# A change to a kernel

A Trainium2 kernel in raw Bass. Each change is traced through the code before it is run; then its result is given, and at the end why.

## The inputs

From the reference program:

~~~python
D_MODEL = 2048
BATCH = 1
SEQ = 256
DEPTH = 1
CHUNK = 64
N_MEM = 256
RMS_EPS = 1e-6
RW_HEADS = 16
RW_HEAD_DIM = 64
RW_WIDTH = RW_HEADS * RW_HEAD_DIM
RW_DECAY_LORA = 64
RW_AAA_LORA = 64
RW_GATE_LORA = 160
RW_GN_EPS = 64e-5
RW_COLS = 3 * RW_WIDTH + RW_DECAY_LORA + RW_AAA_LORA + RW_GATE_LORA
GDN_QK_HEADS = 4
GDN_V_HEADS = 8
GDN_HEAD_DIM = 128
GDN_QK_WIDTH = GDN_QK_HEADS * GDN_HEAD_DIM
GDN_V_WIDTH = GDN_V_HEADS * GDN_HEAD_DIM
GDN_CONV = 4
GDN_CONV_CH = 2 * GDN_QK_WIDTH + GDN_V_WIDTH
GDN_COLS = GDN_CONV_CH + GDN_V_WIDTH + 2 * GDN_V_HEADS
N_BRANCH = 2
BRANCH_WIDTH = 1024
GATE_COLS = N_BRANCH * D_MODEL
IN_COLS = RW_COLS + GDN_COLS + GATE_COLS
MEM_HEADS = 4
MEM_HEAD_DIM = D_MODEL // MEM_HEADS
D_FF = 5632
kernel_name = "rwkv7_gdn_macaron_hybrid"
~~~

The reference program's inputs, by name, type and shape:

~~~text
x: float32 [1, 256, 2048]
mem: float32 [1, 256, 2048]
ffn1_norm: float32 [1, 2048]
ffn1_w_gate: float32 [1, 2048, 5632]
ffn1_w_up: float32 [1, 2048, 5632]
ffn1_w_down: float32 [1, 5632, 2048]
mix_norm: float32 [1, 2048]
w_in: float32 [1, 2048, 10544]
rw_shift_mu: float32 [1, 3360]
rw_w0: float32 [1, 1024]
rw_w2: float32 [1, 64, 1024]
rw_a0: float32 [1, 1024]
rw_a2: float32 [1, 64, 1024]
rw_g2: float32 [1, 160, 1024]
rw_k_k: float32 [1, 1024]
rw_k_a: float32 [1, 1024]
rw_r_k: float32 [1, 16, 64]
rw_ln_w: float32 [1, 1024]
rw_ln_b: float32 [1, 1024]
gdn_conv_w: float32 [1, 4, 2048]
gdn_a_log: float32 [1, 8]
gdn_dt_bias: float32 [1, 8]
gdn_norm_w: float32 [1, 128]
w_lift: float32 [1, 2, 1024, 2048]
w_out: float32 [1, 2048, 2048]
mem_q_norm: float32 [1, 2048]
mem_kv_norm: float32 [1, 2048]
w_mq: float32 [1, 2048, 2048]
w_mk: float32 [1, 2048, 2048]
w_mv: float32 [1, 2048, 2048]
w_mo: float32 [1, 2048, 2048]
ffn2_norm: float32 [1, 2048]
ffn2_w_gate: float32 [1, 2048, 5632]
ffn2_w_up: float32 [1, 2048, 5632]
ffn2_w_down: float32 [1, 5632, 2048]
final_norm: float32 [2048]
~~~

## The kernel

This version passes the check below. Parts that the changes do not touch are left out, as marked.

~~~python
from contextlib import ExitStack
import concourse.bass as bass
from concourse import mybir
F32 = mybir.dt.float32
F32R = mybir.dt.float32r
ALU = mybir.AluOpType
ACT = mybir.ActivationFunctionType
AX_X = mybir.AxisListType.X
ds = bass.ds
P = 128
T = 256
TT = T // P
# ... lines 13 to 16 left out
CW = 512
# ... lines 18 to 20 left out
NDC = D // CW
# ... lines 22 to 40 left out
MH = 4
# ... lines 42 to 45 left out
PRM_LIST = [("ffn1_norm", KT), ("mix_norm", KT), ("mem_q_norm", KT), ("mem_kv_norm", KT), ("ffn2_norm", KT),
# ... lines 47 to 110 left out
def plan():
    prods, turns, nats = {}, {}, {}
    moved = {}
    state = dict(p=0, slot=0, t=0, s=0, n=0, d=0, freed=[0, 0])
    last = [None, None]
    def products(phase, n, nk, ups=None):
        out = []
        for c in range(n):
            k = nk[c % len(nk)]
            par = state["p"] % 2
            if ups is not None and c % 2 == 1:
                released = ("nat_ready", ups + c // 2 + 1)
            else:
                state["freed"][par] += 1
                released = (("pair_free0", "pair_free1")[par], state["freed"][par])
            out.append(dict(par=par, slot=state["slot"], ns=k // SK, free=last[par], released=released,
                            done=state["slot"] + k // SK))
            last[par] = released
# ... lines 129 to 131 left out
    def turned(phase, n, split=True, nat=True, by_pe=None):
        by_pe = n if by_pe is None else by_pe
        turns[phase], nats[phase], moved[phase] = (state["t"] - (n - by_pe), state["s"]), state["n"], state["d"]
# ... lines 135 to 140 left out
    def ffn(tag):
        turned(tag + "norm", NDC, nat=False, by_pe=NDC if tag == "f1" else 1)
        turned(tag + "act", NFC, by_pe=0)
        products(tag + "gu", 2 * NFC, [KT], ups=nats[tag + "act"])
# ... lines 145 to 158 left out
    turned("mk", NDC, False, nat=False, by_pe=0)
    turned("qnorm", NDC, by_pe=0)
# ... lines 161 to 164 left out
    return prods, turns, nats, moved
def build(nc, A):
    prods, turns, nats, moved = plan()
    with ExitStack() as ctx:
        sems = {}
        def sem(name):
            if name not in sems:
                sems[name] = ctx.enter_context(nc.semaphore(name))
            return sems[name]
        base = -(-nc.sbuf_base // 64) * 64
        ctx.enter_context(nc.sbuf_tensor("slab", [P, 207 * 256], F32))
# ... lines 176 to 211 left out
        pp = ctx.enter_context(nc.psum_tensor("pp", [P, 4, CW], F32))
        pa = ctx.enter_context(nc.psum_tensor("pa", [P, 4, T], F32))
        pb = ctx.enter_context(nc.psum_tensor("pb", [P, 4, T], F32))
        def pair(par):
            return pp[:, 2 * par:2 * par + 2, :]
# ... lines 217 to 258 left out
        def multiply_normed(pe, pr, free, tag, live, ahead, width=CW):
            t, s = turns[tag]
# ... lines 261 to 269 left out
        def multiply_slot(pe, pr, j, acts, i=0, width=CW, k0=0, kks=range(SK)):
# ... lines 271 to 274 left out
            for kk in kks:
                k = j * SK + kk
                first, final = k == 0, k == pr["ns"] * SK - 1
                for tt in range(TT):
                    tok = slice(tt * P, (tt + 1) * P)
                    out = pp[:, 2 * pr["par"] + tt, 0:width]
# ... lines 281 to 305 left out
        def spool_out(act, q, spool):
# ... lines 307 to 310 left out
            scaled_copy(act, spool, pr["par"]).then_inc(sem(pr["released"][0]), 1)
# ... lines 312 to 379 left out
        def x_take(dve, tag, gain, c):
            t, s = turns[tag]
            take(dve, t + c, s + c, PRM[gain] + 4 * c)
        def x_low(dve, tag, c):
            x_lo(dve, turns[tag][1] + c, xhi[:, 4 * c:4 * c + 4, :], xlo[:, 4 * c:4 * c + 4, :])
        def x_high(act, tag, c):
            x_hi(act, turns[tag][0] + c, xhi[:, 4 * c:4 * c + 4, :])
# ... lines 387 to 397 left out
                split_hi(act, pr["slot"], j, width=width)
            x_high(act, tag, NDC - 1)
            for j in range(EARLY, KT // SK):
                split_hi(act, pr["slot"], j, width=width)
            norm_root(act, q)
            act.wait_ge(rstd_ready, q + 1)
        def scaled_copy(act, dst, par):
            for tt in range(TT):
                op = nc.scalar.activation(dst[:, tt, :], pp[:, 2 * par + tt, :], ACT.Copy, scale=rstd[:, tt:tt + 1])
            return op
        def scaled_silu(act, dst, par):
            for tt in range(TT):
                op = nc.scalar.activation(dst[:, tt, :], pp[:, 2 * par + tt, :], ACT.Silu, scale=rstd[:, tt:tt + 1])
            return op
        def scaled_take(dve, dst, par, width=CW):
            for tt in range(TT):
                op = nc.vector.tensor_scalar(dst[:, tt, 0:width], pp[:, 2 * par + tt, 0:width], rstd[:, tt:tt + 1], None, ALU.mult)
            return op
        chain = {}
        def link(eng, ins):
            name = {dve_engine: "dve_chain", act_engine: "act_chain", pool_engine: "pool_chain"}[type(eng)]
            chain[name] = chain.get(name, 0) + 1
            ins.then_inc(sem(name), 1)
            eng.wait_ge(sem(name), chain[name])
        dve_engine, act_engine, pool_engine = type(nc.vector), type(nc.scalar), type(nc.gpsimd)
        def x_load(sp, c):
            cols = slice(c * CW, (c + 1) * CW)
            sp.dma_start(h[:, :, cols], A["x"][0].rearrange("(t p) d -> p t d", p=P)[:, :, cols]).then_inc(X_LOADED[c], 16)
        def ffn_load(sp, tag, w_gate, w_up, w_down):
            gu, dn = prods[tag + "gu"], prods[tag + "dn"]
            def chunk(i, beside=()):
                for m, w in enumerate((w_gate, w_up)):
                    for j in range(KT // SK):
                        for slot, c in beside if m == 0 else ():
                            if slot == j:
                                x_load(sp, c)
                        src = w[j * SK * P:(j + 1) * SK * P, ds(i * CW, CW)].rearrange("(k p) n -> p k n", p=P)
                        load_slot(sp, src, gu[m]["slot"], j, i)
            chunk(0, ((0, 0), (2, 1), (4, 2), (4, 3)) if tag == "f1" else ())
            with sp.Fori(1, NFC) as i:
                chunk(i)
            for c in range(NDC):
                for j in range(FT // SK):
                    src = w_down[j * SK * P:(j + 1) * SK * P, c * CW:(c + 1) * CW].rearrange("(k p) n -> p k n", p=P)
                    load_slot(sp, src, dn[c]["slot"], j)
        def ready_of(pr):
            return sem(pr["released"][0]), pr["released"][1]
        def turn_out(pool, d, s=None, dst=None):
            pool.wait_ge(sem("hid_turned"), d + 1)
            if d > 0:
                pool.wait_ge(sem("hid_moved"), 80 * d)
            nc.gpsimd.dma_start(hid_dram[:, :], hid_t[:, :, :, :].rearrange("p b m j -> p (b m j)")).then_inc(sem("hid_moved"), 16)
            pool.wait_ge(sem("hid_moved"), 80 * d + 16)
            if s is not None:
                pool.wait_ge(hi_ready, s)
                pool.wait_ge(x_ready, s)
            landing = xq if dst is None else dst
            for b in range(4):
# ... lines 456 to 466 stand in the diff
            by_tile = hid_t[:, :, :, :].rearrange("p b (k t) j -> p b k t j", t=TT)
            for tt in range(TT):
                op = nc.vector.transpose(by_tile[:, :, :, tt, :], src(tt).rearrange("p (k b j) -> p b k j", b=4, j=32))
            op.then_inc(sem("hid_turned"), 1)
        def nat_turn(dve, d, n):
            dve.wait_ge(nat_ready, n + 1)
            if d is not None:
                dve.wait_ge(sem("hid_moved"), 80 * (d - 1) + 16)
            nc.vector.transpose(hid_t[:, :, :, :], hid[:, :, :, :].rearrange("p k t (b j) -> p b (k t) j", b=4)).then_inc(sem("hid_turned"), 1)
        def h_turn(dve, tag, c, pr):
            dve.wait_ge(sem(pr["released"][0]), pr["released"][1])
            block_turn(dve, moved[tag] + c, lambda tt: h[:, tt, c * CW:(c + 1) * CW])
        def tile_of(part, kk):
            return part[:, kk, :].rearrange("p (t q j) -> p t q j", t=TT, q=4)
# ... lines 481 to 487 stand in the diff
            op.then_inc(hi_ready, 1)
        def moved_lo(dve, tag, c, dst_hi, dst_lo, gain):
            dve.wait_ge(hi_ready, turns[tag][1] + c + 1)
            for kk in range(4):
                at_ = PRM[gain] + 4 * c + kk
                for tt in range(TT):
                    op = nc.vector.scalar_tensor_tensor(tile_of(dst_lo, kk)[:, tt, :, :], landed(kk)[:, tt, :, :], prm[:, at_:at_ + 1],
                                                        tile_of(dst_hi, kk)[:, tt, :, :].bitcast(F32), ALU.mult, ALU.subtract)
            op.then_inc(x_ready, 1)
        def x_moved_hi(act, tag, c, gain):
            moved_hi(act, tag, c, xhi[:, 4 * c:4 * c + 4, :], gain)
        def x_moved_lo(dve, tag, c, gain):
            moved_lo(dve, tag, c, xhi[:, 4 * c:4 * c + 4, :], xlo[:, 4 * c:4 * c + 4, :], gain)
        def hidden_turns(pool, tag):
            for i in range(NFC):
                hidden_out(pool, tag, i)
        def by_token(part):
# ... lines 505 to 511 stand in the diff
            nc.vector.tensor_tensor(by_token(dst_lo), hidden, by_token(dst_hi).bitcast(F32), ALU.subtract).then_inc(x_ready, 1)
        def hidden_hi(act, tag, i, dst):
            act.wait_ge(sem("hid_moved"), 80 * (moved[tag + "act"] + i) + 80)
            nc.scalar.activation(by_token(dst), hidden, ACT.Copy).then_inc(hi_ready, 1)
        def hidden_lo(dve, tag, i, dst_hi, dst_lo):
            dve.wait_ge(hi_ready, turns[tag + "act"][1] + i + 1)
            nc.vector.tensor_tensor(by_token(dst_lo), hidden, by_token(dst_hi).bitcast(F32), ALU.subtract).then_inc(x_ready, 1)
        def ffn_pe(pe, tag):
            gu, dn = prods[tag + "gu"], prods[tag + "dn"]
            t0, s0 = turns[tag + "act"]
            n0 = nats[tag + "act"]
            if tag == "f1":
                live = [(X_LOADED[c], 16) for c in range(NDC)]
                multiply_normed(pe, gu[0], gu[0]["free"], "f1norm", live, 1)
                prm_turn(pe, 0)
                prm_turn(pe, 1)
            else:
                multiply_normed(pe, gu[0], gu[0]["free"], "f2norm", [ready_of(prods["mo"][3])], 2)
            multiply(pe, gu[1], gu[1]["free"], (xhi, xlo))
            with pe.Fori(1, NFC) as i:
                multiply(pe, gu[0], (gu[0]["released"][0], gu[0]["released"][1] + i - 1), (xhi, xlo), i)
                multiply(pe, gu[1], ("nat_ready", n0 + i), (xhi, xlo), i)
            pe.wait_ge(x_ready, s0 + NFC - 1)
            for c in range(NDC):
                late = ((FT // SK - 2, lambda: pe.wait_ge(x_ready, s0 + NFC)),) if c == 0 else ()
                multiply(pe, dn[c], dn[c]["free"], (hhi, hlo), ahead_of=late)
        def ffn_act(act, tag, then=None, gain=None):
            gu, dn = prods[tag + "gu"], prods[tag + "dn"]
            t0, s0 = turns[tag + "act"]
            n0 = nats[tag + "act"]
            def chunk(i, first):
                if not first:
                    for j in range(KT // SK):
                        split_hi(act, gu[0]["slot"], j, i)
                for j in range(KT // SK):
                    split_hi(act, gu[1]["slot"], j, i)
                    if first and tag == "f1" and j < 2:
                        sumsq(act, h, 0, j + 2)
                    if first and tag == "f1" and j == 3:
                        norm_root(act, 0)
                        act.wait_ge(rstd_ready, 1)
                    if j == 4:
                        if not first:
                            hidden_hi(act, tag, i - 1, hhi[:, ds(4 * i - 4, 4), :])
                        act.wait_ge(slot_used, gu[0]["done"] + 16 * i)
                        act.wait_ge(nat_ready, n0 + i)
                        scaled_silu(act, gs, gu[0]["par"]).then_inc(sem(gu[0]["released"][0]), 1)
            chunk(0, True)
            with act.Fori(1, NFC) as i:
                chunk(i, False)
            for c in range(NDC):
                for j in range(FT // SK):
                    split_hi(act, dn[c]["slot"], j)
                    if c == 0 and j == 11:
                        hidden_hi(act, tag, NFC - 1, hhi[:, 4 * NFC - 4:4 * NFC, :])
                    if c > 0 and j == 5:
                        act.wait_ge(sem(dn[c - 1]["released"][0]), dn[c - 1]["released"][1])
                        sumsq(act, h, 1 if tag == "f1" else 5, c - 1)
                    if c > 0 and j == 14 and then is not None:
                        x_moved_hi(act, then, c - 1, gain)
        def ffn_dve(dve, tag, then=None, gain=None):
            gu, dn = prods[tag + "gu"], prods[tag + "dn"]
            t0, s0 = turns[tag + "act"]
            def gated(i):
                dve.wait_ge(slot_used, gu[1]["done"] + 16 * i)
                dve.wait_ge(sem(gu[0]["released"][0]), gu[0]["released"][1] + i)
                for tt in range(TT):
                    op = nc.vector.scalar_tensor_tensor(hid[:, :, tt, :], pp[:, 2 * gu[1]["par"] + tt, :].rearrange("p (k f) -> p k f", f=P),
                                                        rstd[:, tt:tt + 1], gs[:, tt, :].rearrange("p (k f) -> p k f", f=P), ALU.mult, ALU.mult)
                op.then_inc(nat_ready, 1)
                nat_turn(dve, None, nats[tag + "act"] + i)
# ... lines 583 to 602 left out
            for c in range(NDC):
                for j in range(FT // SK):
# ... lines 605 to 613 left out
                    if c > 0 and j == 16 and then is not None:
                        x_moved_lo(dve, then, c - 1, gain)
# ... lines 616 to 623 left out
        def residual(dve, pr, c, scale):
            dve.wait_ge(slot_used, pr["done"])
            hc = h[:, :, c * CW:(c + 1) * CW]
            nc.vector.scalar_tensor_tensor(hc, pair(pr["par"]), scale, hc, ALU.mult, ALU.add).then_inc(sem(pr["released"][0]), 1)
# ... lines 628 to 701 left out
        kt_m = at("kt_m", AR + 16, [MH, 4, 8, 32])
# ... lines 703 to 835 left out
        def mix_nat(dve, pr, m):
# ... lines 837 to 839 left out
            scaled_take(dve, nat, pr["par"]).then_inc(sem(pr["released"][0]), 1)
# ... lines 841 to 883 left out
        def aux_dve(dve):
# ... lines 885 to 890 left out
            scaled_take(dve, nat, AUX["par"], AUXW).then_inc(sem(AUX["released"][0]), 1)
# ... lines 892 to 1026 left out
        def gdn_act(act, hf):
# ... lines 1028 to 1031 left out
            if hf == 0:
# ... lines 1033 to 1040 left out
                scaled_silu(act, z_nat, g[2]["par"]).then_inc(sem(g[2]["released"][0]), 1)
# ... lines 1042 to 1586 left out
        def lift_pe(pe):
            L = prods["lift"]
            s0 = turns["merged"][1]
# ... lines 1590 to 1602 left out
        def lift_act(act):
            L = prods["lift"]
            t0, s0 = turns["merged"]
# ... lines 1606 to 1633 left out
        def lift_dve(dve):
            L = prods["lift"]
            t0, s0 = turns["merged"]
            v_ = nc.vector
            def branch(c, m):
                pr, gate = L[2 * c + m], gates_of[c % 2][1 - m]
                dve.wait_ge(slot_used, pr["done"])
                dve.wait_ge(sem("gates_ready"), c + 1)
                v_.tensor_tensor(gate[:, :, :], gate[:, :, :], pair(pr["par"]), ALU.mult).then_inc(sem(pr["released"][0]), 1)
                dve.wait_ge(sem(pr["released"][0]), pr["released"][1])
            def merge(c):
                if c > 0:
                    dve.wait_ge(sem("hid_turned"), moved["merged"] + c)
                else:
                    dve.wait_ge(sem("r_out_turned"), HALVES)
                    dve.wait_ge(sem("spooled"), 16 * len(BG))
                gate_a, gate_b = gates_of[c % 2]
                if c == NDC - 1:
                    v_.tensor_tensor(nat[:, :, :], gate_a[:, :, :], gate_b[:, :, :], ALU.add).then_inc(nat_ready, 1)
                    return
                parts = [g[:, :, :].rearrange("p t (k f) -> p t k f", f=P) for g in (gate_a, gate_b)]
                v_.tensor_tensor(hid[:, :, :, :].rearrange("p k t f -> p t k f"), *parts, ALU.add).then_inc(nat_ready, 1)
                nat_turn(dve, moved["merged"] + c, nats["merged"] + c)
            for c in range(NDC):
                la, lb = L[2 * c:2 * c + 2]
                for j in range(RING if c == 0 else 0, la["ns"]):
                    split_lo(dve, la["slot"], j)
                if c > 1:
                    plain_lo(dve, "merged", c - 2, mhi[:, 4 * c - 8:4 * c - 4, :], mlo[:, 4 * c - 8:4 * c - 4, :])
                if c > 0:
                    branch(c - 1, 1)
                    merge(c - 1)
                for j in range(lb["ns"]):
                    split_lo(dve, lb["slot"], j)
                    if c == 0 and j == 1:
                        branch(0, 0)
                if c > 0:
                    branch(c, 0)
            for j in range(RING):
                split_lo(dve, prods["out"][0]["slot"], j)
                if j == 1:
                    plain_lo(dve, "merged", 2, mhi[:, 8:12, :], mlo[:, 8:12, :])
            branch(NDC - 1, 1)
            merge(NDC - 1)
            for j in (4, 5):
                split_lo(dve, prods["out"][0]["slot"], j)
            take(dve, t0 + NDC - 1, s0 + NDC - 1)
            x_lo(dve, s0 + NDC - 1, mhi[:, 12:16, :], mlo[:, 12:16, :])
        def attn_pe(pe):
            O, KV, Q, MO = prods["out"], prods["mkv"], prods["mq"], prods["mo"]
            th, nh = turns["mq"][0], nats["mq"]
            tg, sg = turns["merged"]
            def chunks(s, *which):
                return tuple((2 * c, lambda c=c: pe.wait_ge(x_ready, s + c + 1)) for c in which)
            for c in range(NDC):
                late = ((RING, lambda: turn(pe, tg + NDC - 1, nats["merged"] + NDC - 1)),) + chunks(sg, 2, 3) if c == 0 else ()
                multiply(pe, O[c], O[c]["free"], (mhi, mlo), ahead_of=late)
            for c in range(2 * NDC):
                late = chunks(turns["memnorm"][1], 0, 1, 2, 3) if c == 0 else ()
                multiply(pe, KV[c], KV[c]["free"], (nhi, nlo), ahead_of=late)
            def query_turn(g):
                if g > 0:
                    pe.wait_ge(sem("o_take"), 2 * g)
# ... lines 1697 to 1703 stand in the diff
                    for kk in range(MHK):
                        keys = kt_m[:, g, :, TT * kk:TT * kk + TT, :].rearrange("p q t j -> p t q j")
                        mm = nc.tensor.matmul(bank[2][:, tt, :], qt[:, MHK * g + kk, tt * P:(tt + 1) * P], keys,
                                              start=(kk == 0), stop=(kk == MHK - 1))
                mm.then_inc(sem("p_scores"), 1)
            def probabilities_turn(g):
                pe.wait_ge(sem("p_norm"), g + 1)
                for mt in range(TT):
                    for tt in range(TT):
                        mm = nc.tensor.transpose(bank[3][:, mt, tt * P:(tt + 1) * P], pr_m[:, g % 2, tt, mt * P:(mt + 1) * P], ident[:, :])
                mm.then_inc(sem("p_turned"), 1)
            def head(g):
                pe.wait_ge(sem("p_t"), g + 1)
                for kk in range(MHK):
                    for mt in range(TT):
                        mm = nc.tensor.matmul(pa[:, kk, :], v_m[:, mt, g * MHD + kk * P:g * MHD + (kk + 1) * P], pt_m[:, g % 2, mt, :],
                                              start=(mt == 0), stop=(mt == TT - 1))
                    if kk % 2 == 1:
                        mm.then_inc(sem("o_mm"), 1)
            def beside(g):
                return ((1, lambda: query_turn(g)), (2, lambda: scores(g)), (4, lambda: probabilities_turn(g)), (5, lambda: head(g)))
            for c in range(NDC):
                if c == 0:
                    late = chunks(turns["qnorm"][1], 0, 1, 2, 3)
                else:
                    late = beside(c - 1)
                multiply(pe, Q[c], Q[c]["free"], (xhi, xlo), ahead_of=late)
            late = ((0, lambda: pe.wait_ge(sem("o_ready"), 2 * MH - 2)),) + beside(MH - 1)
            late += ((6, lambda: pe.wait_ge(sem("o_ready"), 2 * MH - 1)), (7, lambda: pe.wait_ge(sem("o_ready"), 2 * MH)))
            multiply(pe, MO[0], MO[0]["free"], (qhi, qlo), ahead_of=late)
            for c in range(1, NDC):
                multiply(pe, MO[c], MO[c]["free"], (qhi, qlo))
        def attn_act(act):
            O, KV, Q, MO = prods["out"], prods["mkv"], prods["mq"], prods["mo"]
            split_hi(act, O[0]["slot"], 6)
            split_hi(act, O[0]["slot"], 7)
            norm_root(act, 2)
            for c in range(NDC):
                for j in range(KT // SK if c == 0 else 0, KT // SK):
                    split_hi(act, O[c]["slot"], j)
                    if c > 0 and j == 5:
                        act.wait_ge(sem(O[c - 1]["released"][0]), O[c - 1]["released"][1])
                        sumsq(act, h, 3, c - 1)
                        moved_hi(act, "memnorm", c - 1, nhi[:, 4 * c - 4:4 * c, :], "mem_kv_norm")
            for j in range(RING):
                split_hi(act, KV[0]["slot"], j)
            act.wait_ge(sem(O[3]["released"][0]), O[3]["released"][1])
            sumsq(act, h, 3, 3)
            moved_hi(act, "memnorm", 3, nhi[:, 12:16, :], "mem_kv_norm")
# ... lines 1753 to 1766 stand in the diff
                    kk = MHK * g + 2 * half
                    copy(act, qhi[:, kk:kk + 2, :], xf[:, 2 * half:2 * half + 2, :]).then_inc(sem("o_hi"), 1)
            for g, pr in enumerate(Q[1:] + MO[:1]):
                for j in range(KT // SK):
                    split_hi(act, pr["slot"], j)
                    if j == 0 and g > 0:
                        head_hi(g - 1)
                    if j == 5:
                        act.wait_ge(sem("p_max"), g + 1)
                        for tt in range(TT):
                            op = nc.scalar.activation(pr_m[:, g % 2, tt, :], bank[2][:, tt, :], ACT.Exp, bias=nmx[:, g, tt:tt + 1],
                                                      scale=MHD ** -0.5, accum_out=den[:, g, tt:tt + 1])
                        op.then_inc(sem("p_exp"), 1)
            head_hi(MH - 1)
            for c in range(1, NDC):
                for j in range(KT // SK):
                    split_hi(act, MO[c]["slot"], j)
                    if j == 1 and c > 1:
                        x_moved_hi(act, "f2norm", c - 2, "ffn2_norm")
                    if j == 5:
                        act.wait_ge(sem(MO[c - 1]["released"][0]), MO[c - 1]["released"][1])
                        sumsq(act, h, 4, c - 1)
        def attn_dve(dve):
            O, KV, Q, MO = prods["out"], prods["mkv"], prods["mq"], prods["mo"]
# ... lines 1791 to 1802 stand in the diff
            dve.wait_ge(turned, turns["merged"][0] + NDC)
            normed(msb, "memnorm", 0)
            for c in range(NDC):
                for j in range(KT // SK if c == 0 else 0, KT // SK):
                    split_lo(dve, O[c]["slot"], j)
                    if c > 0 and j == 4:
                        residual(dve, O[c - 1], c - 1, 1.0)
                        normed(msb, "memnorm", c)
                    if c > 0 and j == 7:
                        moved_lo(dve, "memnorm", c - 1, nhi[:, 4 * c - 4:4 * c, :], nlo[:, 4 * c - 4:4 * c, :], "mem_kv_norm")
            for j in range(RING):
                split_lo(dve, KV[0]["slot"], j)
            residual(dve, O[3], 3, 1.0)
# ... lines 1816 to 1823 stand in the diff
                v_.tensor_copy(dst, pa[:, :, :]).then_inc(xf_ready, 1)
            def v_nat(c):
                dve.wait_ge(slot_used, KV[NDC + c]["done"])
                v_.tensor_copy(v_m[:, :, c * CW:(c + 1) * CW], pair(KV[NDC + c]["par"])).then_inc(sem(KV[NDC + c]["released"][0]), 1)
            for c in range(2 * NDC):
                for j in range(RING if c == 0 else 0, KT // SK):
                    split_lo(dve, KV[c]["slot"], j)
                    if j == 4 and 1 <= c <= NDC:
# ... lines 1832 to 1847 stand in the diff
            def q_nat(c):
                dve.wait_ge(slot_used, Q[c]["done"])
# ... lines 1850 to 1856 stand in the diff
            for j in range(EARLY, KT // SK):
                split_lo(dve, Q[0]["slot"], j)
            def probabilities(g):
                dve.wait_ge(sem("p_scores"), g + 1)
                link(dve, v_.tensor_reduce(mx[:, g, :], bank[2], AX_X, ALU.max))
                v_.tensor_scalar(nmx[:, g, :], mx[:, g, :], -MHD ** -0.5, None, ALU.mult).then_inc(sem("p_max"), 1)
                dve.wait_ge(sem("p_exp"), g + 1)
                link(dve, v_.reciprocal(rden[:, g, :], den[:, g, :]))
                for tt in range(TT):
                    op = v_.tensor_scalar(pr_m[:, g % 2, tt, :], pr_m[:, g % 2, tt, :], rden[:, g, tt:tt + 1], None, ALU.mult)
                op.then_inc(sem("p_norm"), 1)
            def turned_probabilities(g):
                dve.wait_ge(sem("p_turned"), g + 1)
                v_.tensor_copy(pt_m[:, g % 2, :, :], bank[3]).then_inc(sem("p_t"), 1)
            def head_lo(g):
                for half in range(2):
                    dve.wait_ge(sem("o_mm"), 2 * g + half + 1)
                    v_.tensor_copy(xf[:, 2 * half:2 * half + 2, :], pa[:, 2 * half:2 * half + 2, :]).then_inc(sem("o_take"), 1)
                for half in range(2):
                    dve.wait_ge(sem("o_hi"), 2 * g + half + 1)
                    kk = MHK * g + 2 * half
                    v_.tensor_tensor(qlo[:, kk:kk + 2, :], xf[:, 2 * half:2 * half + 2, :], qhi[:, kk:kk + 2, :].bitcast(F32),
                                     ALU.subtract).then_inc(sem("o_ready"), 1)
            for g, pr in enumerate(Q[1:] + MO[:1]):
                for j in range(KT // SK):
                    if j == 3:
                        q_nat(g)
                    split_lo(dve, pr["slot"], j)
                    if j == 0 and g > 0:
                        head_lo(g - 1)
                    if j == 3:
                        plain(qt[:, MHK * g:MHK * (g + 1), :], th + g)
                    if j == 5:
                        probabilities(g)
                    if j == 6:
                        turned_probabilities(g)
            head_lo(MH - 1)
            for c in range(1, NDC):
                for j in range(KT // SK):
                    split_lo(dve, MO[c]["slot"], j)
                    if j == 2 and c > 1:
                        x_moved_lo(dve, "f2norm", c - 2, "ffn2_norm")
                    if j == 3:
                        residual(dve, MO[c - 1], c - 1, 1.0)
                        h_turn(dve, "f2norm", c - 1, MO[c - 1])
        fgain = at("fgain", 64, [D])
        def out_cols(c):
            return A["out"][0].rearrange("(t p) d -> p t d", p=P)[:, :, c * CW:(c + 1) * CW]
        def next_hi(act, phase):
            for j in range(RING):
                split_hi(act, prods[phase][0]["slot"], j)
        def next_lo(dve, phase):
            for j in range(RING):
                split_lo(dve, prods[phase][0]["slot"], j)
        def store_y(sp, tile, n):
            sp.wait_ge(sem("y_ready"), n)
            sp.dma_start(y_turned[tile:tile + 4].rearrange("k p t -> p k t"), xf[:, :, :]).then_inc(sem("y_stored"), 16)
        def last_sumsq(act, pr, q):
            act.wait_ge(sem(pr["released"][0]), pr["released"][1])
# ... lines 1916 to 1933 left out
        def _(pool):
# ... lines 1935 to 1965 left out
            chunks_out(pool, "mixnorm", range(NDC - 1))
# ... lines 1967 to 1970 left out
                    src = row_dram[m, 4 * hf:4 * hf + 4].rearrange("(o h) t -> o h t", o=1).to_broadcast([P, 4, T])
                    g.dma_start(dst[:, :, :], src).then_inc(sem(loaded), 16)
            pool.wait_ge(sem("beta_ready"), 1)
            g.dma_start(row_dram[1], beta_t[0:GHV, :]).then_inc(sem("rows_stored"), 16)
            pool.wait_ge(sem("gc_ready"), 1)
            g.dma_start(row_dram[0], gc_t[0:GHV, :]).then_inc(sem("rows_stored"), 16)
            pool.wait_ge(sem("rows_stored"), 32)
            fetch_rows(0)
            def fetch(q, dst, loaded, *free):
                pool.wait_ge(sem("spooled"), 16 * (q + 1))
                for name, value in free:
                    pool.wait_ge(sem(name), value)
                g.dma_start(dst[:, :, :], proj[q].rearrange("(t p) c -> p t c", p=P)).then_inc(sem(loaded), 16)
            def fetch_z(src):
                for p, r in enumerate(halves):
                    g.dma_start(zg[r, :, :], src.rearrange("(c t) d -> t c d", t=C)[:, :, p * 2 * GH:(p + 1) * 2 * GH]).then_inc(sem("z_loaded"), 16)
            z_done = prods["gdn0"][2]["released"]
            pool.wait_ge(sem(z_done[0]), z_done[1])
            g.dma_start(z_dram.rearrange("(t p) c -> p t c", p=P), z_nat[:, :, :]).then_inc(sem("z_loaded"), 16)
            pool.wait_ge(sem("z_loaded"), 16)
            fetch_z(z_dram)
            fetch(0, gs, "gs_loaded")
            fetch_rows(1, ("g_kb", 1), ("g_exps", 2))
            fetch(1, vnat, "vnat_loaded", ("g_mats", 1))
            pool.wait_ge(sem("spooled"), 16 * 3)
            pool.wait_ge(sem("g_out"), 1)
            fetch_z(proj[2])
            store_y(pool, 8, 1)
            fetch(3, gs, "gs_loaded", ("mix_turned", 3))
            for hf in range(HALVES):
                cols = slice(hf * CW, (hf + 1) * CW)
                if hf == 0:
                    pool.wait_ge(sem("g_exps"), 2 * HALVES)
                    pool.wait_ge(sem("inv_dve0"), INV_DVE * HALVES)
                else:
                    pool.wait_ge(sem("inv_dve0"), INV_DVE * (HALVES + 1))
                    pool.wait_ge(sem("inv_dve1"), INV_DVE)
                g.dma_start(wa2[0:LORA_D, :], A["rw_w2"][0][:, cols]).then_inc(sem("lora_loaded"), 16)
                g.dma_start(wa2[LORA_D:P, :], A["rw_a2"][0][:, cols]).then_inc(sem("lora_loaded"), 16)
                g.dma_start(g2a[:, :], A["rw_g2"][0][0:P, cols]).then_inc(sem("lora_loaded"), 16)
                g.dma_start(g2b[0:32, :], A["rw_g2"][0][P:LORA_G, cols]).then_inc(sem("lora_loaded"), 16)
                fetch(4 + 3 * hf, nat, "nat_loaded", ("g_out_turned", HALVES) if hf == 0 else ("r_out_turned", 1))
                store_y(pool, 12 if hf == 0 else 0, HALVES + hf)
                fetch(5 + 3 * hf, gs, "gs_loaded", ("mix_turned", 5 + 3 * hf))
                if hf == 0:
                    fetch(6, gs, "gs_loaded", ("r_var", 1))
            pool.wait_ge(sem("r_y"), NCH * HALVES)
            pool.wait_ge(sem("r_state"), (NCH + 1) * HALVES)
            pool.wait_ge(sem("y_stored"), 16 * (HALVES + 1))
            for tiles, loaded in ((slice(8, 16), "deltanet_loaded"), (slice(0, 4), "rwkv_loaded")):
                g.dma_start(yf[:, tiles, :], y_turned[tiles].rearrange("k p t -> p k t")).then_inc(sem(loaded), 16)
            for c in range(NDC):
                free = (("y_ready", 2 * HALVES), ("slot_used", BG[-1]["done"]), ("nat_ready", nats["merged"] + 1),
                        ("nat_ready", nats["merged"] + 2))[c]
                if c > 1:
                    chunks_out(pool, "merged", (c - 2,))
                fetch(9 + c, gates_of[c % 2][0], gate_loaded("a", c), free)
                fetch(9 + NDC + c, gates_of[c % 2][1], gate_loaded("b", c), free)
# ... lines 2029 to 2036 stand in the diff
            pool.wait_ge(slot_used, prods["f2dn"][0]["slot"])
            g.dma_start(fgain[:, :], A["final_norm"].rearrange("(m d) -> m d", m=1).to_broadcast([P, D])).then_inc(sem("fgain_loaded"), 16)
        @block.sync
        def _(sp):
            ffn_load(sp, "f1", A["ffn1_w_gate"][0], A["ffn1_w_up"][0], A["ffn1_w_down"][0])
            def weights(w, cols, pr, rows0=0):
                for j in range(pr["ns"]):
                    rows = slice(rows0 + j * SK * P, rows0 + (j + 1) * SK * P)
                    load_slot(sp, w[rows, cols].rearrange("(k p) n -> p k n", p=P), pr["slot"], j)
            w_in = A["w_in"][0]
            for j in range(KT // SK):
                rows = slice(j * SK * P, (j + 1) * SK * P)
                s, n, _ = slot_of(AUX["slot"], j)
                sp.wait_ge(wlo_ready, n - RING + 1)
                for at_, c0, c1 in ((0, 3 * RW, RW_COLS), (LORA, BA0, GATE0)):
                    sp.dma_start(raw[:, s, :, at_:at_ + c1 - c0], w_in[rows, c0:c1].rearrange("(k p) n -> p k n", p=P)).then_inc(LOADED[s], 16)
            for hf in range(HALVES):
                g = prods[f"gdn{hf}"]
                for j in range(KT // SK):
                    rows = slice(j * SK * P, (j + 1) * SK * P)
                    s, n, _ = slot_of(g[0]["slot"], j)
                    sp.wait_ge(wlo_ready, n - RING + 1)
                    for at_, c0 in ((0, GDN0 + hf * 256), (256, GDN0 + GQ + hf * 256)):
                        sp.dma_start(raw[:, s, :, at_:at_ + 256], w_in[rows, c0:c0 + 256].rearrange("(k p) n -> p k n", p=P)).then_inc(LOADED[s], 16)
                for m, c0 in ((1, GDN0 + 2 * GQ), (2, Z0)):
                    weights(w_in, slice(c0 + hf * CW, c0 + (hf + 1) * CW), g[m])
            for hf in range(HALVES):
                for m in range(3):
                    weights(w_in, slice(m * RW + hf * CW, m * RW + (hf + 1) * CW), prods[f"rw{hf}"][m])
            for c in range(2 * NDC):
                weights(w_in, slice(GATE0 + c * CW, GATE0 + (c + 1) * CW), prods["gates"][c])
            for c in range(NDC):
                for m in range(2):
                    weights(A["w_lift"][0, 1 - m], slice(c * CW, (c + 1) * CW), prods["lift"][2 * c + m])
                if c == 0:
                    sp.wait_ge(sem("y_split"), 2)
                    for tt in range(TT):
                        sp.dma_start(msb[:, tt, :], A["mem"][0, tt * P:(tt + 1) * P, :]).then_inc(sem("mem_loaded"), 16)
            for phase, ws in (("out", ("w_out",)), ("mkv", ("w_mk", "w_mv")), ("mq", ("w_mq",)), ("mo", ("w_mo",))):
                for m, w in enumerate(ws):
                    for c in range(NDC):
                        weights(A[w][0], slice(c * CW, (c + 1) * CW), prods[phase][NDC * m + c])
            ffn_load(sp, "f2", A["ffn2_w_gate"][0], A["ffn2_w_up"][0], A["ffn2_w_down"][0])
            for c in range(1, NDC):
                sp.wait_ge(sem("out_ready"), c)
                sp.dma_start(out_cols(c), nat[:, :, :] if c == NDC - 1 else h[:, :, c * CW:(c + 1) * CW]).then_inc(stored, 16)
            sp.wait_ge(stored, 16 * NDC)
        @block.scalar
        def _(act):
            act.dma_start(gs[0:KT, 0, 0:P], A["ffn1_norm"][0].rearrange("(m p) -> m p", p=P)).then_inc(sem("gain_loaded"), 16)
            nc.scalar.preload_act_table(ACT.Silu)
            first = prods["f1gu"][0]["slot"]
            split_hi(act, first, 0)
            x_high(act, "f1norm", 0)
            split_hi(act, first, 1)
            split_hi(act, first, 2)
            x_high(act, "f1norm", 1)
            split_hi(act, first, 3)
# ... lines 2095 to 2115 left out
            for j in range(RING):
                split_hi(act, prods["f2gu"][0]["slot"], j)
                if j == 1:
                    x_moved_hi(act, "f2norm", 2, "ffn2_norm")
# ... lines 2120 to 2137 left out
        def _(dve):
# ... lines 2139 to 2158 left out
            for j in range(RING):
                split_lo(dve, prods["f2gu"][0]["slot"], j)
                if j == 2:
                    x_moved_lo(dve, "f2norm", 2, "ffn2_norm")
# ... lines 2163 to 2167 left out
            for tt in range(TT):
                hc = h[:, tt, 3 * CW:4 * CW]
                nc.vector.scalar_tensor_tensor(hc, pair(last["par"])[:, tt, :], 0.5, hc, ALU.mult, ALU.add).then_inc(sem(last["released"][0]), 1)
# ... lines 2171 to 2193 left out
def prm_sources(A):
# ... lines 2195 to 2198 left out
    out = [("ffn1_norm", rows(A["ffn1_norm"][0]), KT), ("mix_norm", rows(A["mix_norm"][0]), KT),
           ("mem_q_norm", rows(A["mem_q_norm"][0]), KT), ("mem_kv_norm", rows(A["mem_kv_norm"][0]), KT),
# ... lines 2201 to 2209 left out
_INS = ['x', 'mem', 'ffn1_norm', 'ffn1_w_gate', 'ffn1_w_up', 'ffn1_w_down', 'mix_norm', 'w_in', 'rw_shift_mu', 'rw_w0',
        'rw_w2', 'rw_a0', 'rw_a2', 'rw_g2', 'rw_k_k', 'rw_k_a', 'rw_r_k', 'rw_ln_w', 'rw_ln_b', 'gdn_conv_w',
        'gdn_a_log', 'gdn_dt_bias', 'gdn_norm_w', 'w_lift', 'w_out', 'mem_q_norm', 'mem_kv_norm', 'w_mq', 'w_mk',
# ... lines 2213 to 2227 left out
~~~

## The check

Each version is built for the chip and then run in the instruction-level simulator with its race detector on. The run must end, and the outputs must be finite and agree with the reference within bounds. A version can fail by a data race, a semaphore race, a deadlock, NaN or inf, wrong values, a read of memory that it has not written, or a refusal by the build. The simulator fills memory that was never written with NaN and refuses most reads of bytes that still belong to an earlier tile.

## Change 1, to the kernel above

~~~diff
--- before.py
+++ after.py
@@ -456,11 +456,13 @@
                 rows = slice(32 * b, 32 * b + 32)
                 nc.gpsimd.dma_start(landing[rows, :, :, :].rearrange("p q m j -> p q (m j)"),
                                     hid_dram.rearrange("(q i) e -> i q e", q=4)[:, :, 256 * b:256 * b + 256]).then_inc(sem("hid_moved"), 16)
+        def place(tag, c):
+            return moved["mk"] + 2 * c + (tag == "qnorm") if tag in ("mk", "qnorm") else moved[tag] + c
         def hidden_out(pool, tag, i):
             turn_out(pool, moved[tag + "act"] + i, turns[tag + "act"][1] + i)
         def chunks_out(pool, tag, chunks):
             for c in chunks:
-                turn_out(pool, moved[tag] + c, turns[tag][1] + c)
+                turn_out(pool, place(tag, c), turns[tag][1] + c)
         def block_turn(dve, d, src):
             if d > 0:
                 dve.wait_ge(sem("hid_moved"), 80 * (d - 1) + 16)
@@ -481,7 +483,7 @@
         def landed(kk):
             return xq[:, :, 2 * kk:2 * kk + 2, :].rearrange("p q t j -> p t q j")
         def moved_hi(act, tag, c, dst, gain):
-            act.wait_ge(sem("hid_moved"), 80 * (moved[tag] + c) + 80)
+            act.wait_ge(sem("hid_moved"), 80 * place(tag, c) + 80)
             for kk in range(4):
                 at_ = PRM[gain] + 4 * c + kk
                 op = nc.scalar.activation(tile_of(dst, kk), landed(kk), ACT.Copy, scale=prm[:, at_:at_ + 1])
@@ -505,7 +507,7 @@
             return part.rearrange("p k (t q j) -> p (k t) q j", t=TT, q=4)
         hidden = xq[:, :, :, :].rearrange("p q m j -> p m q j")
         def plain_hi(act, tag, c, dst):
-            act.wait_ge(sem("hid_moved"), 80 * (moved[tag] + c) + 80)
+            act.wait_ge(sem("hid_moved"), 80 * place(tag, c) + 80)
             nc.scalar.activation(by_token(dst), hidden, ACT.Copy).then_inc(hi_ready, 1)
         def plain_lo(dve, tag, c, dst_hi, dst_lo):
             dve.wait_ge(hi_ready, turns[tag][1] + c + 1)
@@ -1697,7 +1699,7 @@
                 turn(pe, th + g, nh + g)
             def scores(g):
                 pe.wait_ge(xf_ready, th + g + 1)
-                pe.wait_ge(sem("hid_moved"), 80 * (moved["mk"] + g) + 80)
+                pe.wait_ge(sem("hid_moved"), 80 * place("mk", g) + 80)
                 if g > 0:
                     pe.wait_ge(sem("p_exp"), g)
                 for tt in range(TT):
@@ -1753,14 +1755,12 @@
             for c in range(2 * NDC):
                 for j in range(RING if c == 0 else 0, KT // SK):
                     split_hi(act, KV[c]["slot"], j)
-                    if c == NDC and j == 5:
+                    if c == 1 and j == 5:
                         norm_root(act, 3)
-                    if c > NDC and j == (4, 3, 1)[c - NDC - 1]:
-                        x_moved_hi(act, "qnorm", c - NDC - 1, "mem_q_norm")
+                    if 2 <= c < NDC + 2 and j == 6:
+                        x_moved_hi(act, "qnorm", c - 2, "mem_q_norm")
             for j in range(KT // SK):
                 split_hi(act, Q[0]["slot"], j)
-                if j == 0:
-                    x_moved_hi(act, "qnorm", 3, "mem_q_norm")
             def head_hi(g):
                 for half in range(2):
                     act.wait_ge(sem("o_take"), 2 * g + half + 1)
@@ -1791,12 +1791,12 @@
             th = turns["mq"][0]
             v_ = nc.vector
             def normed(src, tag, c):
-                dve.wait_ge(sem("hid_turned"), moved[tag] + c)
+                dve.wait_ge(sem("hid_turned"), place(tag, c))
                 for tt in range(TT):
                     op = v_.tensor_scalar(hid[:, :, tt, :], src[:, tt, c * CW:(c + 1) * CW].rearrange("p (k f) -> p k f", f=P),
                                           rstd[:, tt:tt + 1], None, ALU.mult)
                 op.then_inc(nat_ready, 1)
-                nat_turn(dve, moved[tag] + c, nats[tag] + c)
+                nat_turn(dve, place(tag, c), nats[tag] + c)
             split_lo(dve, O[0]["slot"], 6)
             split_lo(dve, O[0]["slot"], 7)
             norm_scale(dve, 2)
@@ -1816,8 +1816,8 @@
             moved_lo(dve, "memnorm", 3, nhi[:, 12:16, :], nlo[:, 12:16, :], "mem_kv_norm")
             def k_turn(c):
                 dve.wait_ge(slot_used, KV[c]["done"])
-                block_turn(dve, moved["mk"] + c, lambda tt: pp[:, 2 * KV[c]["par"] + tt, :])
-                dve.wait_ge(sem("hid_turned"), moved["mk"] + c + 1)
+                block_turn(dve, place("mk", c), lambda tt: pp[:, 2 * KV[c]["par"] + tt, :])
+                dve.wait_ge(sem("hid_turned"), place("mk", c) + 1)
                 dve.sem_inc(sem(KV[c]["released"][0]), 1)
             def plain(dst, t):
                 dve.wait_ge(turned, t + 1)
@@ -1832,16 +1832,14 @@
                         k_turn(c - 1)
                     if j == 4 and c > NDC:
                         v_nat(c - 1 - NDC)
-                    if j == 5 and c == NDC:
+                    if j == 5 and c == 1:
                         norm_scale(dve, 3)
-                    if c > NDC and j == (5, 4, 2)[c - NDC - 1]:
-                        x_moved_lo(dve, "qnorm", c - NDC - 1, "mem_q_norm")
-                    if c >= NDC and j == (6, 6, 5, 3)[c - NDC]:
-                        normed(h, "qnorm", c - NDC)
+                    if 2 <= c < NDC + 2 and j == 0:
+                        normed(h, "qnorm", c - 2)
+                    if 2 <= c < NDC + 2 and j == 7:
+                        x_moved_lo(dve, "qnorm", c - 2, "mem_q_norm")
             for j in range(RING):
                 split_lo(dve, Q[0]["slot"], j)
-                if j == 1:
-                    x_moved_lo(dve, "qnorm", 3, "mem_q_norm")
             v_nat(NDC - 1)
             for j in range(RING, EARLY):
                 split_lo(dve, Q[0]["slot"], j)
@@ -1850,7 +1848,7 @@
                 if c > 0:
                     dve.wait_ge(turned, th + c)
                 else:
-                    dve.wait_ge(sem("hid_turned"), moved["qnorm"] + NDC)
+                    dve.wait_ge(sem("hid_turned"), place("qnorm", NDC - 1) + 1)
                 v_.tensor_copy(nat[:, :, :], pair(Q[c]["par"])).then_inc(nat_ready, 1)
                 dve.wait_ge(nat_ready, nats["mq"] + c + 1)
                 dve.sem_inc(sem(Q[c]["released"][0]), 1)
@@ -2029,8 +2027,8 @@
             chunks_out(pool, "merged", (NDC - 2,))
             chunks_out(pool, "memnorm", range(NDC))
             for head in range(MH):
-                turn_out(pool, moved["mk"] + head, dst=kt_m[:, head, :, :, :])
-            chunks_out(pool, "qnorm", range(NDC))
+                turn_out(pool, place("mk", head), dst=kt_m[:, head, :, :, :])
+                chunks_out(pool, "qnorm", (head,))
             pool.wait_ge(sem("o_ready"), 2 * MH)
             chunks_out(pool, "f2norm", range(NDC - 1))
             hidden_turns(pool, "f2")
~~~

### Trace

1. Diff, hunk by hunk.
   - A new `place(tag, c)` gives turn numbers: mk c becomes M+2c, qnorm c becomes M+2c+1, with M = `moved["mk"]`. Other tags keep `moved[tag] + c`.
   - `chunks_out`, `moved_hi` and `plain_hi` take their `hid_moved` numbers from it.
   - `scores` waits on it for `kt_m`.
   - `attn_act`: `norm_root(act, 3)` moves to c=1, j=5; `x_moved_hi` for qnorm moves to c=2..5, j=6; the call beside Q[0] goes.
   - `normed` uses `place` for `hid_turned` and `nat_turn`.
   - `k_turn` uses `place`.
   - `attn_dve`: `norm_scale` moves to c=1, j=5; `normed(h)` to c=2..5, j=0; `x_moved_lo` to c=2..5, j=7; the call beside Q[0] goes.
   - `q_nat(0)` waits `place("qnorm", 3) + 1`.
   - Pool alternates an mk head with a qnorm chunk.

2. Does the numbering cover the same range? NDC = 2048/512 = 4 and MH = 4. `turned("mk", ..., by_pe=0)` is followed directly by `turned("qnorm", NDC, by_pe=0)`, and both take moved turns, so the old numbers were M..M+3 and M+4..M+7. The new ones are M, M+2, M+4, M+6 and M+1, M+3, M+5, M+7. The total stays eight, so f2norm still begins at M+8. The conditional expression binds over the whole sum, and `(tag == "qnorm")` adds 0 or 1.

3. Does DVE turn in that order? In the KV loop `k_turn(c - 1)` runs at j=4 for c=1..4 and `normed(h, "qnorm", c - 2)` at j=0 for c=2..5. By hand: c=1 gives k0; c=2 gives q0, k1; c=3 gives q1, k2; c=4 gives q2, k3; c=5 gives q3. That is M, M+1, ..., M+7. Pool's loop `turn_out(place("mk", head))`, then `chunks_out("qnorm", (head,))`, has the same order. The unindexed counts of `hid_turned` and `hid_moved` therefore fit.

4. Can `hid` or `hid_t` be overwritten early? q0: `normed` waits `hid_turned` >= M+1, met by k0, so the memnorm 3 transpose has finished reading `hid`. `nat_turn` with d=M+1 waits `hid_moved` >= 80M+16, which is k0's store out of `hid_t`. Then k1: `block_turn` with d=M+2 waits 80(M+1)+16, q0's store. Last, q3: `hid_turned` >= M+7 from k3, and 80(M+6)+16 from k3's store. Could partial DMA increments from another turn fill such a count? Pool waits `hid_moved` >= 80*d before each store and 80*d+16 before the four loads, so nothing else is in flight at those thresholds. The Trainium skill's DMA page warns of two DMAs sharing a semaphore; these full-count waits close it.

5. `hid_dram`: k1's store could overlap q0's loads from it. The wait for 80(M+2) before that store covers all four of q0's loads. Ordered.

6. `xq` has a new interleaving. mk lands in `kt_m`, not `xq`. qnorm 0 lands after `hi_ready` and `x_ready` reach s0, thus after memnorm's last reads by both engines. qnorm 1 needs s0+1, which `x_moved_hi(0)` and `x_moved_lo(0)` provide at c=2. q3 needs s0+3, from chunk 2 at c=4. hi/lo order remains memnorm then qnorm 0..3, and mk is not split, so these counts do not shift.

7. Deadlock, first trip. ACT at c=2, j=6 waits 80(M+1)+80. This needs k0 turned (DVE c=1, j=4), q0 turned (DVE c=2, j=0), and Pool through turn M+1. DVE's part needs ACT splits before c=2, j=1 and k0's store. Pool's part needs memnorm only. DVE at c=2, j=4 waits `slot_used` for KV[1], whose splits are already issued by both engines, and q0's store. At j=7 DVE waits `hi_ready`, provided after ACT's j=6 split; `split_lo` j=7 needs only ACT's next split, which waits on nothing from that `x_moved_lo`.
   Middle trip, c=4: q2 needs k2's store (Pool after q1's loads, which need chunk 0's split at c=2); k3 needs q2's store. Pool reaches q2's loads with s0+2 from c=3. No backward dependence.
   Last trip, c=5: q3 needs k3's store, after q2's loads. ACT at c=5, j=6 receives q3, which DVE turned at j=0; DVE j=7 closes it. The internals of `split_hi` and `split_lo` are left out; the order of splits is unchanged.

8. PE side. Does a later k release stall a KV product forever? KV[2] needs KV[0]'s pair, released after k0 turns at c=1, j=4. KV[3] needs k1, at c=2, j=4. KV[4] needs k2 at c=3, j=4, and KV[5] k3 at c=4, j=4. Each comes before a DVE wait on that later product: `k_turn(2)` at c=3 needs KV[2] done, released one trip earlier. That agrees.

9. Are `rstd` and the sums ready at c=1? `sumsq(act, h, 3, 3)` and `residual(dve, O[3], ...)` both precede the KV loop. All memnorm readers of the old `rstd` precede `residual(O[3])` on DVE, and ACT waits for O[3]'s release before `norm_root`. `norm_scale` is followed by k1's and q0's work, with no other norm until 4. The bodies of `norm_root` and `norm_scale` are left out, but the index order 2, 3, 4 stays.

10. Is `xhi`/`xlo` free at c=2? This write moves three trips earlier. KV products read `nhi, nlo`; O read `mhi, mlo`. q0's landing implies `slot_used` reached KV[0]'s done count, so all O matmuls precede the write. Sharing with `nhi` or `nlo` would have conflicted in the passing order too, where chunk 0 was written at c=5 while KV[5..7] still read them. `kt_m` and `v_m` live into the scores along with `xhi`, so they are separate. `msb`'s last printed read is the memnorm `normed`, earlier. The address lines are left out. The last gates reads of `xhi` precede O on PE.

11. `h` is read by q0 at c=2; `norm_scale(3)` depends on `sumsq` after O[3]'s residual, and MO's residuals come much later.

12. Consumers: `scores(g)` waits 80(M+2g)+80, head g's keys fully landed. Q[0] waits `x_ready` for all four chunks, raised by c=5. `q_nat(0)` waits M+8, equal to the old value, after the last read of `hid`. `nat_ready` stays memnorm, qnorm, mq, since mk uses none. Nothing is left waiting on a removed call.

13. Weighing: turn numbers, DVE order and Pool order agree on every trip, and no circular wait appeared. The riskiest access is the earlier write of `xhi`, closed by `act.wait_ge(sem("hid_moved"), 80 * place(tag, c) + 80)`, which implies KV[0] is done; unseen address sharing is the remaining doubt. The forecast is a pass.

Verdict before the run: it passes the check (chance of passing: 88 in 100).

### Result

The version passed the check. It also gave the right result on a Trainium2 chip.

## Why change 1 passed

A near version deadlocked:

~~~text
DeadlockException: Deadlock detected!
simulate(): machine quiescent with 12 timeline(s) still parked — deadlock:
  Core 0: DVE waits for an instruction of its own.
  The program has branches, so an instruction said to be still to come may never run.
  Core 0: DVE is stuck at I-6919 (TensorCopy, kernel.py:1852): hid_turned (Sem129) is 29 and must be >= 30. DVE I-7092 (StreamTranspose, kernel.py:471) would add 1, but comes 91 instructions after this wait, on the same engine; 4 more instructions would add to it.
[cut]
~~~

From that version to this one:

~~~diff
--- before.py
+++ after.py
@@ -1849,5 +1849,5 @@
                     dve.wait_ge(turned, th + c)
                 else:
-                    dve.wait_ge(sem("hid_turned"), place("qnorm", NDC))
+                    dve.wait_ge(sem("hid_turned"), place("qnorm", NDC - 1) + 1)
                 v_.tensor_copy(nat[:, :, :], pair(Q[c]["par"])).then_inc(nat_ready, 1)
                 dve.wait_ge(nat_ready, nats["mq"] + c + 1)
~~~

The reordering stays consistent because one order is used everywhere: DVE turns k0, q0, k1, q1, ..., k3, q3 as turns M to M+7 (M is `moved["mk"]`), Pool alternates `turn_out(place("mk", head), ...)` with `chunks_out(pool, "qnorm", (head,))`, and every wait on these turns that the diff changes takes its number from `place`. The easiest place to break it is `q_nat(0)`, which needs the count just after the last turn.

Under the old numbering `moved["qnorm"] + NDC` was M+8. Under the interleaved numbering one index past the end is not one turn past the end: `place("qnorm", NDC)` is M + 2·4 + 1 = M+9, while the last turn is M+7 and the count reaches M+8. The passing line, `place("qnorm", NDC - 1) + 1`, gives M+6+1+1 = M+8.

The near version's message fits: `hid_turned` is 29 and must be >= 30, so M is 21. The missing increment is on DVE itself, 91 instructions later, so an in-order queue never reaches it. The rule comes from the code's numbering and the message: where DVE itself supplies the increments, a DVE wait may count only those issued before it. The same wait also holds `q_nat(0)` until q3's transpose has finished reading `hid`.

The version was also right on the chip.

The trace in hindsight. Step 12 decided it: it evaluated the `q_nat(0)` wait as M+8, the value after q3's turn. Steps 2 and 3 supply the numbering and the order that make this number right.

Step 8 is false at "`k_turn(2)` at c=3 needs KV[2] done, released one trip earlier": KV[2] needs k0, turned at c=1, which is two trips before c=3. The conclusion stands.

Step 9 rested on the left-out bodies of `norm_root` and `norm_scale`, and step 10 on left-out buffer addresses. The pass settles both for the simulator, and the chip run for that run's outputs.

To carry over. When turn numbers are interleaved, re-evaluate each "count after the last turn" with real numbers: in a strided numbering, the number at index n is not the last turn's number plus one. A wait on the engine that supplies the increments must not ask for one issued after it.
